# A change to a kernel

A Trainium2 kernel in Tile. Each change is traced through the code before it is run; then its result is given, and at the end why.

## The inputs

From the reference program:

~~~python
D_MODEL = 2048
BATCH = 1
SEQ = 256
DEPTH = 1
N_ATT_HEADS = 8
HEAD_DIM = 128
ATT_WIDTH = N_ATT_HEADS * HEAD_DIM
MOBA_BLOCK = 256
MOBA_TOPK = 3
Q_CHUNK = 128
N_SGU_GROUPS = 8
SGU_GROUP_DIM = 128
SGU_WIDTH = N_SGU_GROUPS * SGU_GROUP_DIM
SGU_CHUNK = 128
IN_SPLITS = (ATT_WIDTH, ATT_WIDTH, ATT_WIDTH, ATT_WIDTH,
             SGU_WIDTH, SGU_WIDTH, SGU_WIDTH,
             D_MODEL, D_MODEL)
IN_WIDTH = 4 * ATT_WIDTH + 3 * SGU_WIDTH + 2 * D_MODEL
EPS = 1e-6
NEG_INF = -1e30
kernel_name = "hybrid_moba_gmlp_gated_layer"
_drawn_inputs = setup_inputs
def setup_inputs(seed: int = 0) -> dict:
    key = jax.random.key(seed)
    ks = jax.random.split(key, 12)
    f32 = jnp.float32
    x = jax.random.normal(ks[0], (BATCH, SEQ, D_MODEL), f32)
    norm_g = 1.0 + 0.02 * jax.random.normal(ks[1], (DEPTH, D_MODEL), f32)
    w_in = jax.random.normal(ks[2], (DEPTH, D_MODEL, IN_WIDTH), f32) * D_MODEL ** -0.5
    q_norm_g = 1.0 + 0.02 * jax.random.normal(ks[3], (DEPTH, HEAD_DIM), f32)
    k_norm_g = 1.0 + 0.02 * jax.random.normal(ks[4], (DEPTH, HEAD_DIM), f32)
    sgu_norm_g = 1.0 + 0.02 * jax.random.normal(ks[5], (DEPTH, SGU_GROUP_DIM), f32)
    w_spatial = jax.random.normal(ks[6], (DEPTH, N_SGU_GROUPS, SGU_CHUNK, SGU_CHUNK), f32) * SGU_CHUNK ** -0.5
    b_spatial = 1.0 + 0.1 * jax.random.normal(ks[7], (DEPTH, N_SGU_GROUPS, SGU_CHUNK), f32)
    w_proj_a = jax.random.normal(ks[8], (DEPTH, ATT_WIDTH, D_MODEL), f32) * ATT_WIDTH ** -0.5
    w_proj_b = jax.random.normal(ks[9], (DEPTH, SGU_WIDTH, D_MODEL), f32) * SGU_WIDTH ** -0.5
    w_out = jax.random.normal(ks[10], (DEPTH, D_MODEL, D_MODEL), f32) * D_MODEL ** -0.5
    return {"x": x, "norm_g": norm_g, "w_in": w_in, "q_norm_g": q_norm_g,
            "k_norm_g": k_norm_g, "sgu_norm_g": sgu_norm_g, "w_spatial": w_spatial,
            "b_spatial": b_spatial, "w_proj_a": w_proj_a, "w_proj_b": w_proj_b,
            "w_out": w_out}
def setup_inputs(seed=0):
    import zlib
    import numpy as np
    out = dict(_drawn_inputs(seed))
    spreads = {}
    factors = {'norm_g': 6.342, 'q_norm_g': 8.0, 'k_norm_g': 8.0, 'sgu_norm_g': 8.0, 'b_spatial': 2.845}
    for name, (base, spread) in spreads.items():
        noise = np.random.default_rng([zlib.crc32(name.encode()), seed]).standard_normal(out[name].shape)
        drawn = base * np.exp(spread * noise) if base else spread * noise
        out[name] = __import__('jax').numpy.asarray(drawn.astype(out[name].dtype))
    for name, factor in factors.items():
        out[name] = (out[name] * factor).astype(out[name].dtype)
    return out
~~~

## The kernel

This version passes the check below.

~~~python
from contextlib import ExitStack
import numpy as np
import concourse.bacc as bacc
import concourse.bass as bass
import concourse.tile as tile
from concourse import mybir
from concourse.bass_utils import run_bass_kernel_spmd
from concourse.masks import make_identity
from concourse._compat import with_exitstack
F32 = mybir.dt.float32
F32R = mybir.dt.float32r
BF16 = mybir.dt.bfloat16
U8 = mybir.dt.uint8
AF = mybir.ActivationFunctionType
ALU = mybir.AluOpType
AX = mybir.AxisListType
P = 128
S = 256
D = 2048
KT = D // P
H = 8
EPS = 1e-6
NEG_INF = -1e30
ATT_SCALE = P ** -0.5
WORDS = 2048
B = 512
COLS = {"q": 0, "k": 1024, "v": 2048, "za": 3072, "ub": 4096, "vb": 5120, "zb": 6144,
        "ga": 7168, "gb": 9216}
SK = (0, 1, 2, 3)
MIXED = (4, 5, 0, 1, 6, 2, 3, 7)
LATE = (5, 6, 0, 1, 2, 3, 4, 7)
GATE = (5, 0, 1, 6, 2, 3, 4, 7)
OUT = ((0, 1, 4, 2, 5, 3, 6, 7), (4, 0, 1, 5, 2, 3, 6, 7))
PLAIN = (0, 1, 2, 3, 4, 5, 6, 7)
GATE6 = (6, 0, 1, 2, 3, 4, 5, 7)
ORDER = {"vb": (4, 5, 6, 0, 1, 2, 3, 7)}
FIVE = ("g",)
SIX = ()
SCRATCH = ("vb", "ub", "zb", "g", "out")
NVEC = KT + 2 + H
def sevens(name, c):
    return SK + (4, 5)[:2 if name == "g" and c in SIX else name in FIVE]
def schedule():
    s = []
    def quad(name, c, order):
        s.extend(("quad", name, c, kp, n) for n, kp in enumerate(order))
    quad("q", 0, PLAIN)
    for name in ("k", "v", "za", "vb", "ub", "zb"):
        quad(name, 0, ORDER.get(name, MIXED))
    for c in range(4):
        quad("g", c, GATE6 if c in SIX else GATE)
        s.extend(("proj", "proj", c, q, q) for q in range(4))
    for c in range(2):
        quad("out", c, OUT[c])
    return s
@with_exitstack
def hybrid_layer_kernel(
    ctx: ExitStack,
    tc: tile.TileContext,
    w: bass.AP,
    xT: bass.AP,
    x: bass.AP,
    wsT: bass.AP,
    sg: bass.AP,
    out: bass.AP,
):
    nc = tc.nc
    G = schedule()
    NG = len(G)
    const = ctx.enter_context(tc.tile_pool(name="const", bufs=1))
    big = ctx.enter_context(tc.tile_pool(name="big", bufs=10))
    unit = ctx.enter_context(tc.tile_pool(name="unit", bufs=10))
    wpool = ctx.enter_context(tc.tile_pool(name="wpool", bufs=6))
    small = ctx.enter_context(tc.tile_pool(name="small", bufs=4))
    psum = ctx.enter_context(tc.tile_pool(name="psum", bufs=1, space=bass.MemoryType.PSUM))
    dram = ctx.enter_context(tc.tile_pool(name="dram", bufs=1, space=bass.MemoryType.DRAM))
    def slot(dtype, name):
        return big.tile([P, WORDS], dtype, tag="big", name=name)
    def u(name, dtype=F32):
        return unit.tile([P, B], dtype, tag="u", name=name)
    def bank(b, name):
        return psum.tile([P, B], F32, tag=f"b{b}", name=name)
    def f(ap):
        return ap.bitcast(F32)
    engines = (mybir.EngineType.SP, mybir.EngineType.Pool, mybir.EngineType.Activation, mybir.EngineType.DVE,
               mybir.EngineType.PE)
    ctx.enter_context(tc.manual_schedule(engines=set(engines)))
    raw, wh, wl, th, tl = {}, {}, {}, {}, {}
    pre = {}
    ring = [dram.tile([P, B], F32, tag=f"ring{n}", name=f"ring{n}") for n in range(10)]
    def strassen(i):
        if i >= NG or G[i][0] != "quad" or G[i][1] == G[0][1]:
            return False
        return G[i][3] in sevens(*G[i][1:3])
    def load_piece(i, a, b):
        nc.sync.dma_start(raw[i][:, a:b], w[i, :, a:b])
    def new_raw(i):
        raw[i] = wpool.tile([P, WORDS], F32, tag="raw", bufs=4, name=f"raw{i}")
    def pre_copy(i):
        if i < NG and strassen(i) and G[i][1] in SCRATCH:
            pre[i] = ring[len(pre) % len(ring)]
            nc.sync.dma_start(pre[i], w[i, :, 0:B])
    def pre_sum(i):
        if i in pre:
            nc.gpsimd.dma_start(pre[i], w[i, :, B:2 * B], accum_op=ALU.add)
    def load(i, pieces=1):
        if i >= NG:
            return
        new_raw(i)
        if i in pre:
            nc.sync.dma_start(raw[i][:, 0:B], pre[i])
            load_piece(i, B, WORDS)
            return
        n = WORDS // pieces
        for a in range(pieces):
            load_piece(i, a * n, (a + 1) * n)
    def halve(h, l, r):
        nc.scalar.copy(h, r)
        nc.vector.tensor_tensor(l, r, f(h), op=ALU.subtract)
    def split(i, pieces=1, js=None, mid=(), late=()):
        def run(hook):
            for fn, a in hook:
                fn(*a)
        if i >= NG:
            run(mid)
            run(late)
            return
        r = raw[i]
        if not strassen(i):
            if i not in wh:
                wh[i] = wpool.tile([P, WORDS], F32R, tag="wh", bufs=3, name=f"wh{i}")
                wl[i] = wpool.tile([P, WORDS], F32R, tag="wl", bufs=3, name=f"wl{i}")
            n = WORDS // pieces
            for j in js or range(pieces):
                sl = slice(j * n, (j + 1) * n)
                halve(wh[i][:, sl], wl[i][:, sl], r[:, sl])
            run(mid)
            run(late)
            return
        t = wpool.tile([P, 3 * B], F32, tag="t", bufs=1, name=f"t{i}")
        wh[i] = wpool.tile([P, WORDS], F32R, tag="wh", bufs=3, name=f"wh{i}")
        wl[i] = wpool.tile([P, WORDS], F32R, tag="wl", bufs=3, name=f"wl{i}")
        th[i] = wpool.tile([P, 3 * B], F32R, tag="th", bufs=3, name=f"th{i}")
        tl[i] = wpool.tile([P, 3 * B], F32R, tag="tl", bufs=2, name=f"tl{i}")
        T1, T2, T3 = (t[:, a * B:(a + 1) * B] for a in range(3))
        if i in pre:
            nc.scalar.copy(wh[i], r)
            run(mid)
        else:
            nc.scalar.copy(wh[i][:, B:], r[:, B:])
            run(mid)
            nc.vector.tensor_tensor(r[:, 0:B], r[:, 0:B], r[:, B:2 * B], op=ALU.add)
            nc.scalar.copy(wh[i][:, 0:B], r[:, 0:B])
        nc.vector.tensor_tensor(T2, r[:, 0:B], r[:, 2 * B:3 * B], op=ALU.add)
        nc.vector.tensor_tensor(T1, T2, r[:, B:2 * B], op=ALU.subtract)
        nc.vector.tensor_tensor(T3, T2, r[:, 3 * B:], op=ALU.add)
        nc.scalar.copy(th[i], t)
        run(late)
        nc.vector.tensor_tensor(wl[i], r, f(wh[i]), op=ALU.subtract)
        nc.vector.tensor_tensor(tl[i], t, f(th[i]), op=ALU.subtract)
    X = {}
    def heads(ap):
        return ap.rearrange("p (h d) -> p h d", d=P)
    xv = u("xv")
    vec0 = xv[:, 0:NVEC]
    vec = const.tile([P, NVEC], F32, name="vec")
    xt = [slot(F32, f"xt{i}").rearrange("p (k t) -> p k t", t=S) for i in range(2)]
    xh, xl = [], []
    def load_x(p0, p1):
        nc.sync.dma_start(xt[p0 // 8][:, p0 % 8:(p1 - 1) % 8 + 1, :],
                          xT[:, NVEC + p0 * S:NVEC + p1 * S].rearrange("p (k t) -> p k t", t=S))
    new_raw(0)
    nc.sync.dma_start(xv[:, 0:NVEC + S], xT[:, 0:NVEC + S])
    load_piece(0, 0, B)
    load_piece(0, B, 2 * B)
    load_x(1, 2)
    load_piece(0, 2 * B, WORDS)
    load_x(2, 4)
    load(1, pieces=2)
    load_x(4, 8)
    load(2, pieces=2)
    load_x(8, 10)
    load(3, pieces=2)
    load_x(10, 12)
    load_x(12, 16)
    xn = [slot(F32, f"xnat{m}") for m in range(2)]
    def load_nat():
        for m in range(2):
            nc.sync.dma_start(xn[m], x[m * P:(m + 1) * P, :])
    for i in range(2):
        xh.append(slot(F32R, f"xuh{i}").rearrange("p (k t) -> p k t", t=S))
        xl.append(slot(F32R, f"xul{i}").rearrange("p (k t) -> p k t", t=S))
    warm = unit.tile([P, B], BF16, tag="u", name="warm")
    nc.vector.memset(warm, 0.0)
    ps_w = bank(0, "ps_w")
    for _ in range(8):
        nc.tensor.matmul(ps_w, warm[:, 0:P], warm, start=True, stop=True)
    def split_x(kp, js=None):
        i, a = kp // 4, 2 * (kp % 4)
        for j in js or range(2):
            src = xv[:, NVEC:NVEC + S] if kp + j == 0 else xt[i][:, a + j, :]
            nc.scalar.activation(xt[i][:, a + j, :], src, AF.Copy, scale=vec0[:, 2 * kp + j:2 * kp + j + 1])
        sl = slice(a + js[0], a + js[0] + 1) if js else slice(a, a + 2)
        src = xt[i][:, sl, :]
        nc.scalar.copy(xh[i][:, sl, :], src)
        nc.vector.tensor_tensor(xl[i][:, sl, :], src, f(xh[i][:, sl, :]), op=ALU.subtract)
    ident = const.tile([P, P], F32, name="ident")
    make_identity(nc, ident)
    mhalf = const.tile([P, 8], F32, name="mhalf")
    nc.gpsimd.memset(mhalf[:, 0:4], -0.5)
    ninf = mhalf[:, 4:5]
    nc.gpsimd.memset(ninf, NEG_INF)
    tri_f = u("tri_f").rearrange("p (h t) -> p h t", t=P)
    nc.gpsimd.memset(tri_f, 1.0)
    nc.gpsimd.affine_select(out=tri_f, in_=tri_f, pattern=[[0, 4], [1, P]], base=0,
                            channel_multiplier=-1, compare_op=ALU.is_gt, fill=0.0)
    tri = const.tile([P, 4, P], U8, name="tri")
    nc.gpsimd.tensor_copy(tri, tri_f)
    gain = const.tile([P, P], F32, name="gain")
    def load_mix():
        X["ws"] = [u(f"ws{c}") for c in range(2)]
        for c in range(2):
            t = heads(X["ws"][c])
            nc.sync.dma_start(t, wsT[:, 4 * c:4 * c + 4, :])
        nc.sync.dma_start(gain, bass.AP(tensor=sg.tensor, offset=sg.offset, ap=[[0, P], [1, P]]))
    def causal_mix():
        for c in range(2):
            t = heads(X["ws"][c])
            nc.gpsimd.affine_select(out=t, in_=t, pattern=[[0, 4], [1, P]], base=0,
                                    channel_multiplier=-1, compare_op=ALU.is_ge, fill=0.0)
    rstd = const.tile([P, 2], F32, name="rstd")
    ssum = const.tile([P, 2], F32, name="ssum")
    def rsqrt(dst, src, n, count):
        ms = small.tile([P, 8], F32, tag="ms", name="ms")
        nc.vector.tensor_scalar(ms[:, :n], src, 1.0 / count, EPS, op0=ALU.mult, op1=ALU.add)
        nc.gpsimd.tensor_tensor(dst, ms[:, :n], mhalf[:, :n], op=ALU.pow)
    def stats():
        for m in range(2):
            nc.scalar.activation(xn[m], xn[m], AF.Square, accum_out=ssum[:, m:m + 1])
        rsqrt(rstd, ssum, 2, D)
    def spare(t):
        return t.rearrange("p (k h) t -> p k h t", h=2)[:, :, 0, P:]
    def forms_4():
        Fs = u("F4").rearrange("p (a k t) -> p a k t", a=4, t=P)
        four_forms(Fs, xt[1][:, 0:2, :])
        X["F4"] = Fs[:, :, 0]
    F5h, F5l = (const.tile([P, B], F32R, name=n).rearrange("p (a k t) -> p a k t", a=4, t=P) for n in ("F5h", "F5l"))
    def forms_5():
        Fs = u("F5").rearrange("p (a k t) -> p a k t", a=4, t=P)
        four_forms(Fs, xt[1][:, 2:4, :])
        nc.scalar.copy(F5h, Fs)
        nc.vector.tensor_tensor(F5l, Fs, f(F5h), op=ALU.subtract)
    def halves_4():
        nc.scalar.copy(spare(xh[0]), X["F4"])
        nc.vector.tensor_tensor(spare(xl[0]), X["F4"], f(spare(xh[0])), op=ALU.subtract)
    def forms(src, name):
        Fs = slot(F32, f"F{name}").rearrange("p (a k t) -> p a k t", a=4, t=P)
        four_forms(Fs, src)
        X["F", name] = Fs
    def four_forms(Fs, src):
        X4 = src.rearrange("p (k h) t -> p k h t", h=2)
        a11, a12, a21, a22 = X4[:, :, 0, 0:P], X4[:, :, 1, 0:P], X4[:, :, 0, P:], X4[:, :, 1, P:]
        F = [Fs[:, a] for a in range(4)]
        nc.vector.tensor_tensor(F[0], a22, a21, op=ALU.subtract)
        nc.vector.scalar_tensor_tensor(F[1], F[0], -1.0, a11, op0=ALU.mult, op1=ALU.subtract)
        nc.vector.tensor_tensor(F[2], a11, a21, op=ALU.subtract)
        nc.vector.tensor_tensor(F[3], a12, F[1], op=ALU.add)
    def halves_f(name):
        Fh = X["Fh", name] = slot(F32R, f"Fh{name}").rearrange("p (a k t) -> p a k t", a=4, t=P)
        Fl = X["Fl", name] = slot(F32R, f"Fl{name}").rearrange("p (a k t) -> p a k t", a=4, t=P)
        nc.scalar.copy(Fh, X["F", name])
        nc.vector.tensor_tensor(Fl, X["F", name], f(Fh), op=ALU.subtract)
    def three(acc, hi, lo, bh, bl, start, stop, first=False):
        order = ((lo, bh), (hi, bh), (hi, bl))
        if first:
            order = ((hi, bh), (lo, bh), (hi, bl))
        for n, (a, b) in enumerate(order):
            nc.tensor.matmul(acc, a, b, start=(start and n == 0), stop=(stop and n == 2))
    BLK = {"12": 0, "11": 1, "22": 2, "21": 3}
    def direct(L, hs, ls, i, kp, start, stop):
        t, a = kp // 4, 2 * (kp % 4)
        order = [(c, kh) for c in range(4) for kh in range(2)]
        if i == 0:
            order = [(c, kh) for kh in range(2) for col in (1, 0) for c in (col, 2 + col)]
        for c, kh in order:
            r, col = c // 2, c % 2
            hi = hs[t][:, a + kh, r * P:(r + 1) * P]
            lo = ls[t][:, a + kh, r * P:(r + 1) * P]
            o = BLK[f"{kh + 1}{col + 1}"] * B
            three(L[c], hi, lo, wh[i][:, o:o + B], wl[i][:, o:o + B], start[c == 3] and kh == 0, stop and kh == 1,
                  first=(i == 0))
    def seven(E, L, i, kp, first, last, started, hs, ls, Fh, Fl):
        a = 2 * (kp % 4)
        def A(kh, r):
            return hs[kp // 4][:, a + kh, r * P:(r + 1) * P], ls[kp // 4][:, a + kh, r * P:(r + 1) * P]
        def Fm(n):
            if G[i][1] != "out" and kp == 4:
                return spare(hs[0])[:, n], spare(ls[0])[:, n]
            if G[i][1] != "out" and kp == 5:
                return F5h[:, n, 0], F5l[:, n, 0]
            return Fh[:, n, kp % 4, :], Fl[:, n, kp % 4, :]
        def W(b):
            o = BLK[b] * B
            return wh[i][:, o:o + B], wl[i][:, o:o + B]
        def T(n):
            if n == 0:
                return W("12")
            return th[i][:, (n - 1) * B:n * B], tl[i][:, (n - 1) * B:n * B]
        for acc, (hi, lo), (bh, bl) in ((L[0], A(1, 0), W("21")), (L[1], Fm(3), W("22")), (E[0], A(0, 0), W("11")),
                                       (E[3], Fm(0), T(0)), (E[2], Fm(2), T(1)), (E[1], Fm(1), T(2)),
                                       (L[2], A(1, 1), T(3))):
            three(acc, hi, lo, bh, bl, first if any(acc is e for e in E) else not started, last and any(acc is e for e in E))
    def early(E, name, res=None):
        c11, h, c22, c12 = (u(f"{name}_{n}") for n in ("c11", "h", "c22", "c12"))
        nc.scalar.copy(c11, E[0])
        nc.vector.tensor_tensor(h, E[1], c11, op=ALU.add)
        nc.vector.tensor_tensor(c12, E[3], h, op=ALU.add)
        nc.vector.tensor_tensor(h, E[2], h, op=ALU.add)
        nc.vector.tensor_tensor(c22, E[3], h, op=ALU.add)
        if res:
            for t, r, op in ((c11, res[0], ALU.add), (c12, res[1], ALU.subtract), (h, res[2], ALU.add),
                             (c22, res[3], ALU.subtract)):
                nc.vector.tensor_tensor(t, t, r, op=op)
        return c11, c12, h, c22
    def final_one(L, e, j, sl=slice(0, B)):
        nc.vector.tensor_tensor(e[j][:, sl], L[j][:, sl], e[j][:, sl], op=ALU.subtract if j % 2 else ALU.add)
    def final(L, e):
        for j in range(4):
            final_one(L, e, j)
        c11, c12, h, c22 = e
        return [[c11, c12], [h, c22]]
    QUARTERS = ((0, 0), (1, 0), (0, 1), (1, 1))
    def squares(name, n):
        m, c = QUARTERS[n]
        C = X[name][m][c]
        ss = X["ss", name, n] = small.tile([P, 4], F32, tag="ss", bufs=8, name="ss")
        junk = u("junk")
        scale = rstd[:, m:m + 1] if name == "k" else 1.0
        for h in range(4):
            nc.scalar.activation(junk[:, h * P:(h + 1) * P], C[:, h * P:(h + 1) * P], AF.Square,
                                 scale=scale, accum_out=ss[:, h:h + 1])
    def root(name, n):
        X["rs", name, n] = small.tile([P, 4], F32, tag="rs", bufs=8, name="rs")
        rsqrt(X["rs", name, n], X["ss", name, n], 4, P)
    def norm(name, n):
        m, c = QUARTERS[n]
        C = X[name][m][c]
        rs = X["rs", name, n]
        if name == "k":
            nc.scalar.activation(rs, rs, AF.Copy, scale=rstd[:, m:m + 1])
        for h in range(4):
            sl = C[:, h * P:(h + 1) * P]
            nc.scalar.activation(sl, sl, AF.Copy, scale=rs[:, h:h + 1])
        if name == "vb":
            t = heads(C)
            nc.vector.tensor_tensor(t, t, gain[:, None, :].to_broadcast([P, 4, P]), op=ALU.mult)
    def func(name, fn):
        for m in range(2):
            for c in range(2):
                nc.scalar.activation(X[name][m][c], X[name][m][c], fn, scale=rstd[:, m:m + 1])
    def transpose4(b, src, name):
        ps = bank(b, name)
        for h in range(4):
            nc.tensor.transpose(ps[:, h * P:(h + 1) * P], src[:, h * P:(h + 1) * P], ident)
        return ps.rearrange("p (h t) -> p h t", t=P)
    def turn_qk(name, banks):
        dst = X[name + "T"] = slot(F32, name + "T").rearrange("p (h t) -> p h t", t=S)
        col = KT + (0 if name == "q" else 1)
        for n, (m, c) in enumerate(((0, 0), (1, 0), (0, 1), (1, 1))):
            ps = transpose4(banks[n], X[name][m][c], f"ps_{name}T{m}{c}")
            nc.scalar.activation(dst[:, 4 * c:4 * c + 4, m * P:(m + 1) * P], ps, AF.Copy, scale=vec[:, col:col + 1])
    def score(banks):
        X["S1"] = slot(F32, "S1").rearrange("p (h t) -> p h t", t=S)
        for hg in range(2):
            X["S0", hg] = u(f"S0{hg}").rearrange("p (h t) -> p h t", t=P)
        qT, kT = X["qT"], X["kT"]
        n = 0
        for hg in range(2):
            for c, b in ((0, 0), (1, 0), (1, 1)):
                ps = bank(banks[n % 4], f"ps_s{c}{hg}{b}")
                n += 1
                for h in range(4):
                    nc.tensor.matmul(ps[:, h * P:(h + 1) * P], qT[:, 4 * hg + h, c * P:(c + 1) * P],
                                     kT[:, 4 * hg + h, b * P:(b + 1) * P], start=True, stop=True)
                pv = ps.rearrange("p (h t) -> p h t", t=P)
                dst = X["S0", hg] if c == 0 else X["S1"][:, 4 * hg:4 * hg + 4, b * P:(b + 1) * P]
                nc.scalar.copy(dst, pv)
                if b == c:
                    nc.vector.copy_predicated(dst, tri, ninf[:, None, :].to_broadcast([P, 4, P]))
    def scores(hg, c):
        return X["S0", hg] if c == 0 else X["S1"][:, 4 * hg:4 * hg + 4, :]
    def soft_max(hg):
        for c in range(2):
            mx = small.tile([P, 4], F32, tag="mx", name="mx")
            nc.vector.reduce_max(mx, scores(hg, c), axis=AX.X)
            nm = X["nm", c, hg] = small.tile([P, 4], F32, tag="nm", name="nm")
            nc.vector.tensor_scalar_mul(nm, mx, -ATT_SCALE)
    def soft_exp(hg):
        for c in range(2):
            s = scores(hg, c)
            sm = X["sm", c, hg] = small.tile([P, 4], F32, tag="sm", name="sm")
            for h in range(4):
                nc.scalar.activation(s[:, h, :], s[:, h, :], AF.Exp, bias=X["nm", c, hg][:, h:h + 1],
                                     scale=ATT_SCALE, accum_out=sm[:, h:h + 1])
    def soft_sum(hg):
        for c in range(2):
            rc = X["rc", c, hg] = small.tile([P, 4], F32, tag="rc", bufs=4, name="rc")
            nc.vector.reciprocal(rc, X["sm", c, hg])
    def turn_p(hg, banks):
        pt = X["PT", hg] = slot(F32, f"PT{hg}")[:, 0:12 * P].rearrange("p (n h t) -> p n h t", n=3, t=P)
        for n, (c, b) in enumerate(((0, 0), (1, 0), (1, 1))):
            s = scores(hg, c)
            ps = bank(banks[n], f"ps_p{hg}{n}")
            for h in range(4):
                nc.tensor.transpose(ps[:, h * P:(h + 1) * P], s[:, h, b * P:(b + 1) * P], ident)
            nc.scalar.activation(pt[:, n], ps.rearrange("p (h t) -> p h t", t=P), AF.Copy, scale=rstd[:, b:b + 1])
    def attend(hg, banks):
        v, pt = X["v"], X["PT", hg]
        for c in range(2):
            ps = bank(banks[c], f"ps_a{hg}{c}")
            for h in range(4):
                sl = slice(h * P, (h + 1) * P)
                nc.tensor.matmul(ps[:, sl], pt[:, c, h, :], v[0][hg][:, sl], start=True, stop=(c == 0))
                if c == 1:
                    nc.tensor.matmul(ps[:, sl], pt[:, 2, h, :], v[1][hg][:, sl], start=False, stop=True)
            za = X["za"][c][hg]
            for h in range(4):
                sl = slice(h * P, (h + 1) * P)
                nc.scalar.activation(za[:, sl], za[:, sl], AF.Copy, scale=X["rc", c, hg][:, h:h + 1])
            with tc.high_priority():
                nc.vector.tensor_tensor(za, ps, za, op=ALU.mult)
    def mix(banks):
        for c in range(2):
            for m in range(2):
                vn = X["vb"][m][c]
                ps = bank(banks[2 * c + m], f"ps_m{c}{m}")
                for j in range(4):
                    sl = slice(j * P, (j + 1) * P)
                    nc.tensor.matmul(ps[:, sl], X["ws"][c][:, sl], vn[:, sl], start=True, stop=True)
                for j in range(4):
                    sl = slice(j * P, (j + 1) * P)
                    g = KT + 2 + 4 * c + j
                    nc.scalar.activation(vn[:, sl], ps[:, sl], AF.Identity, bias=vec[:, g:g + 1])
    def spatial():
        for m in range(2):
            for c in range(2):
                nc.vector.tensor_tensor(X["ub"][m][c], X["ub"][m][c], X["vb"][m][c], op=ALU.mult)
    def gate_b():
        for m in range(2):
            for c in range(2):
                nc.vector.tensor_tensor(X["zb"][m][c], X["zb"][m][c], X["ub"][m][c], op=ALU.mult)
    def halves(dst_h, dst_l, ps):
        nc.scalar.copy(dst_h, ps)
        nc.vector.tensor_tensor(dst_l, ps, f(dst_h), op=ALU.subtract)
    def turn_z(name, banks):
        X[name + "h"] = slot(F32R, name + "h").rearrange("p (k t) -> p k t", t=S)
        X[name + "l"] = slot(F32R, name + "l").rearrange("p (k t) -> p k t", t=S)
        for n, (m, c) in enumerate(((0, 0), (1, 0), (0, 1), (1, 1))):
            ps = transpose4(banks[n % len(banks)], X[name][m][c], f"ps_{name}{m}{c}")
            d = (slice(None), slice(4 * c, 4 * c + 4), slice(m * P, (m + 1) * P))
            halves(X[name + "h"][d], X[name + "l"][d], ps)
    def turn_m(c, banks):
        i = c % 2
        for a in ("mh", "ml") + (("mf",) if i == 0 else ()):
            if (a, i) not in X:
                X[a, i] = slot(F32 if a == "mf" else F32R, f"{a}{i}").rearrange("p (k t) -> p k t", t=S)
        for m in range(2):
            ps = transpose4(banks[m % len(banks)], X["m", c][m], f"ps_mT{c}{m}")
            d = (slice(None), slice(c // 2, 8, 2), slice(m * P, (m + 1) * P))
            if i == 0:
                nc.scalar.copy(X["mf", i][d], ps)
            if c == 0 and m == 1:
                continue
            halves(X["mh", i][d], X["ml", i][d], ps)
    def merge(c, Y):
        g = X["g", c]
        for m in range(2):
            nc.vector.tensor_tensor(g[m][0], Y[m], g[m][0], op=ALU.mult)
        for m in range(2):
            nc.vector.tensor_tensor(g[m][1], Y[2 + m], g[m][1], op=ALU.mult)
            nc.vector.tensor_tensor(g[m][0], g[m][0], g[m][1], op=ALU.add)
        X["m", c] = [g[0][0], g[1][0]]
    def mm_rows(acc, hl, i, kts, k0, first, last, by_row=False):
        order = [(kk, m) for kk in range(4) for m in range(2)]
        if by_row:
            order = [(kk, m) for m in range(2) for kk in range(4)]
        for kk, m in order:
            hi, lo = hl(k0 + kk, m)
            three(acc[m], hi, lo, wh[i][:, kk * B:(kk + 1) * B], wl[i][:, kk * B:(kk + 1) * B],
                  first and kk == 0, last and kk == 3)
    xres = {}
    def load_res(c):
        xres[c] = [u(f"xres{c}{j}") for j in range(4)]
        for j, t in enumerate(xres[c]):
            m, o = j // 2, (2 * c + j % 2) * B
            nc.scalar.dma_start(t, x[m * P:(m + 1) * P, o:o + B])
    def post_out(c, L, e):
        for j in range(4):
            m, o = j // 2, (2 * c + j % 2) * B
            pieces = 2 if (c, j) == (1, 3) else 1
            n = B // pieces
            for a in range(pieces):
                sl = slice(a * n, (a + 1) * n)
                final_one(L, e, j, sl)
                nc.sync.dma_start(out[m * P:(m + 1) * P, o + a * n:o + (a + 1) * n], e[j][:, sl])
    first = {}
    for i, g in enumerate(G):
        first.setdefault((g[1], g[2]), i)
    later = {}
    def at(i, fn, *a, when="post"):
        later.setdefault((i, when), []).append((fn, a))
    free = {}
    def aux(fn, *a, n0=0, n1=4):
        fn(*a, free["banks"][n0:n1])
    i0 = first["q", 0]
    at(i0 + 3, load_nat)
    at(i0 + 4, lambda: nc.scalar.copy(vec, vec0))
    at(i0 + 4, forms_4)
    at(i0 + 4, forms_5)
    at(i0 + 5, lambda: forms(xt[0], "x"))
    at(i0 + 5, stats)
    at(i0 + 6, halves_f, "x")
    at(i0 + 8, halves_4)
    def normalise(name, i):
        for n in range(4):
            at(i + n, squares, name, n)
            at(i + 1 + n, root, name, n)
            at(i + 2 + n, norm, name, n)
    i0 = first["k", 0]
    normalise("q", i0 + 1)
    i0 = first["v", 0]
    at(i0 + 0, turn_qk, "q", None)
    normalise("k", i0 + 1)
    i0 = first["za", 0]
    at(i0 + 0, turn_qk, "k", None)
    at(i0 + 1, score, None)
    for hg in range(2):
        at(i0 + 2 + hg, soft_max, hg)
        at(i0 + 3 + hg, soft_exp, hg, when="mid")
        at(i0 + 4 + hg, soft_sum, hg)
    i0 = first["vb", 0]
    at(i0 + 0, turn_p, 0, None)
    at(i0 + 0, func, "za", AF.Silu, when="mid")
    at(i0 + 1, turn_p, 1, None)
    at(i0 + 1, attend, 0, None)
    at(i0 + 2, attend, 1, None)
    at(i0 + 3, load_mix)
    i0 = first["ub", 0]
    at(i0 + 0, turn_z, "za", None)
    at(i0 + 0, causal_mix)
    at(i0 + 1, func, "vb", AF.Gelu_apprx_tanh, when="mid")
    normalise("vb", i0 + 2)
    i0 = first["zb", 0]
    at(i0 + 0, mix, None)
    at(i0 + 1, func, "ub", AF.Gelu_apprx_tanh, when="mid")
    at(i0 + 2, spatial)
    i0 = first["g", 0]
    at(i0 + 1, func, "zb", AF.Silu, when="mid")
    at(i0 + 5, gate_b)
    at(first["proj", 0] + 0, turn_z, "zb", "late")
    i0 = first["proj", 3]
    at(i0 + 0, turn_m, 0, "L01")
    at(i0 + 1, turn_m, 2, "L23")
    at(i0 + 2, lambda: forms(X["mf", 0], "m"), when="pre")
    at(i0 + 2, halves_f, "m", when="pre")
    at(i0 + 2, turn_m, 1, "L01")
    i0 = first["out", 0]
    at(i0 + 0, turn_m, 3, "L3")
    at(i0 + 2, load_res, 0)
    at(first["out", 1] - 1, load_res, 1)
    split_x(0, [0])
    split(0, 4, [0])
    split(0, 4, [1])
    split_x(0, [1])
    split(0, 4, [2])
    split(0, 4, [3])
    for kp in range(1, 4):
        split_x(kp)
        if kp < 2:
            split(kp, 4)
    def fac(name):
        if name == "out":
            return [X.get(("mh", i)) for i in range(2)], [X.get(("ml", i)) for i in range(2)]
        return xh, xl
    def direct22(i):
        return any(not strassen(j) for j in range(i - G[i][4], i))
    SOON = {first["proj", 3] + 3}
    E, L = [0, 2, 4, 3], [1, 5, 6, 7]
    e = None
    def take(i, when):
        return later.pop((i, when), [])
    def run(todo):
        for fn, a in todo:
            a = list(a)
            if a and fn in (turn_qk, score, turn_p, attend, turn_z, mix, turn_m):
                if a[-1] is None:
                    a[-1] = list(E)
                    if fn is turn_p and a[0] == 1:
                        a[-1] = [E[3], E[0], E[1]]
                    if fn is attend:
                        a[-1] = E[2 * a[0]:]
                elif a[-1] == "late":
                    a[-1] = E[2:4] + L[0:2]
                elif a[-1] == "L01":
                    a[-1] = L[0:2]
                elif a[-1] == "L23":
                    a[-1] = L[2:4]
                elif a[-1] == "L3":
                    a[-1] = L[3:4]
            fn(*a)
    for i, (kind, name, c, kp, n) in enumerate(G):
        if i:
            load(i + 3)
        pre_copy(i + 11)
        pre_sum(i + 8)
        plain = i < 8
        done = []
        if kind == "quad":
            if n == 0:
                if i and G[i - 1][0] == "quad":
                    E, L = L, E
                Lt = [bank(b, f"acc_{name}{c}_{j}") for j, b in enumerate(L[:3])]
                Et, begun = None, False
            if len(Lt) == 3 and (plain or not strassen(i)):
                Lt.append(bank(L[3], f"acc_{name}{c}_3"))
            if strassen(i) and Et is None:
                Et = [bank(b, f"seven_{name}{c}_{j}") for j, b in enumerate(E)]
            if strassen(i):
                left = [j for j in range(i + 1, i + 8 - n) if strassen(j)]
                f8 = "m" if name == "out" else "x"
                seven(Et, Lt, i, kp, not begun, not left, n > 0, *fac(name), X["Fh", f8], X["Fl", f8])
                begun = True
                if not left:
                    done.append(("early", Et, f"{name}{c}", xres.get(c) if name == "out" else None))
            else:
                direct(Lt, *fac(name), i, kp, (n == 0, not direct22(i)), n == 7)
            if n == 7:
                done.append(("quad", Lt))
        elif kind == "proj":
            if n % 2 == 0:
                Y = (Y if n else []) + [bank(E[n + m], f"y{n}_{c}{m}") for m in range(2)]
            z = ("za", "zb")[n // 2]
            def hl(k, m):
                return (X[z + "h"][:, k, m * P:(m + 1) * P], X[z + "l"][:, k, m * P:(m + 1) * P])
            mm_rows(Y[n // 2 * 2:], hl, i, None, 4 * (n % 2), n % 2 == 0, n % 2 == 1)
            if n == 3:
                done.append(("proj", Y))
        def evacuate(i=i, name=name, c=c, plain=plain, done=done):
            nonlocal e
            for what, *a in done:
                if what == "early":
                    e = early(*a)
                elif what == "proj":
                    merge(c, *a)
                elif plain:
                    X[name] = [[u(f"{name}{m}{j}") for j in range(2)] for m in range(2)]
                    for j in range(4):
                        nc.scalar.activation(X[name][j // 2][j % 2], a[0][j], AF.Copy, scale=rstd[:, j // 2:j // 2 + 1])
                elif name == "out":
                    post_out(c, a[0], e)
                elif name == "g":
                    X["g", c] = final(a[0], e)
                    for m in range(2):
                        for j in range(2):
                            nc.scalar.activation(X["g", c][m][j], X["g", c][m][j], AF.Sigmoid, scale=rstd[:, m:m + 1])
                else:
                    X[name] = final(a[0], e)
        run(take(i, "pre"))
        soon = i in SOON
        split(i + 2, 2 if i < 2 else 1, mid=take(i, "mid"), late=[(evacuate, ())] if soon else ())
        if i < 4:
            split_x(i + 4)
        if not soon:
            evacuate()
        run(take(i, "post"))
def weight_stream(w_in, w_proj_a, w_proj_b, w_out):
    g = []
    wi = w_in.reshape(KT, P, -1)
    wo = w_out.reshape(KT, P, -1)
    pa = w_proj_a.reshape(8, P, -1)
    pb = w_proj_b.reshape(8, P, -1)
    for kind, name, c, kp, n in schedule():
        if kind == "quad":
            if name == "g":
                c0 = [COLS["ga"] + c * B, COLS["gb"] + c * B]
            elif name == "out":
                c0 = [2 * c * B, (2 * c + 1) * B]
            else:
                c0 = [COLS[name], COLS[name] + B]
            src = wo if name == "out" else wi
            blk = {f"{a + 1}{b + 1}": src[kp + 8 * a, :, c0[b]:c0[b] + B] for a in range(2) for b in range(2)}
            g.append(np.concatenate([blk["12"], blk["11"], blk["22"], blk["21"]], axis=1))
        else:
            q = n % 2
            g.append((pa, pb)[n // 2][4 * q:4 * q + 4, :, c * B:(c + 1) * B].transpose(1, 0, 2).reshape(P, WORDS))
    return np.ascontiguousarray(np.stack(g))
def kernel(x, norm_g, w_in, q_norm_g, k_norm_g, sgu_norm_g, w_spatial, b_spatial,
           w_proj_a, w_proj_b, w_out):
    x = np.asarray(x)
    xs = x[0]
    pair = [kp + 8 * h for kp in range(8) for h in range(2)]
    ins = {
        "w": weight_stream(*(np.asarray(a)[0] for a in (w_in, w_proj_a, w_proj_b, w_out))),
        "xT": np.ascontiguousarray(np.concatenate(
            [np.asarray(norm_g)[0].reshape(KT, P)[pair].T, np.asarray(q_norm_g)[0][:, None],
             np.asarray(k_norm_g)[0][:, None], np.asarray(b_spatial)[0].T,
             xs.reshape(S, KT, P)[:, pair].transpose(2, 1, 0).reshape(P, KT * S)], axis=1)),
        "x": np.ascontiguousarray(xs),
        "wsT": np.ascontiguousarray(np.asarray(w_spatial)[0].transpose(2, 0, 1)),
        "sg": np.ascontiguousarray(np.asarray(sgu_norm_g)[0]),
    }
    nc = bacc.Bacc("TRN2", target_bir_lowering=False, num_devices=1, dynamic_dma_scratch_size=1024)
    args = [nc.dram_tensor(f"in_{n}", a.shape, mybir.dt.from_np(a.dtype), kind="ExternalInput").ap()
            for n, a in ins.items()]
    args.append(nc.dram_tensor("out_0", (S, D), F32, kind="ExternalOutput").ap())
    with tile.TileContext(nc) as tc:
        hybrid_layer_kernel(tc, *args)
    r = run_bass_kernel_spmd(nc, [{f"in_{n}": a for n, a in ins.items()}], core_ids=[0])
    return r.results[0]["out_0"].reshape(x.shape)
~~~

## The check

Each version is built for the chip and then run in the instruction-level simulator with its race detector on. The run must end, and the outputs must be finite and agree with the reference within bounds. A version can fail by a data race, a semaphore race, a deadlock, NaN or inf, wrong values, a read of memory that it has not written, or a refusal by the build. The simulator fills memory that was never written with NaN and refuses most reads of bytes that still belong to an earlier tile. Tile gives a tile its slot at its first write; tiles of one tag take their slots in the order in which the code first writes them, while other ready work may be reordered; a deadlock over slots is found when the kernel is built.

## Change 1, to the kernel above

~~~diff
--- before.py
+++ after.py
@@ -1,3 +1,4 @@
+import inspect
 from contextlib import ExitStack
 import numpy as np
 import concourse.bacc as bacc
@@ -30,7 +31,7 @@
 MIXED = (4, 5, 0, 1, 6, 2, 3, 7)
 LATE = (5, 6, 0, 1, 2, 3, 4, 7)
 GATE = (5, 0, 1, 6, 2, 3, 4, 7)
-OUT = ((0, 1, 4, 2, 5, 3, 6, 7), (4, 0, 1, 5, 2, 3, 6, 7))
+OUT = ((0, 1, 2, 4, 3, 5, 6, 7), (4, 0, 1, 5, 2, 3, 6, 7))
 PLAIN = (0, 1, 2, 3, 4, 5, 6, 7)
 GATE6 = (6, 0, 1, 2, 3, 4, 5, 7)
 ORDER = {"vb": (4, 5, 6, 0, 1, 2, 3, 7)}
@@ -254,6 +255,7 @@
         nc.scalar.copy(spare(xh[0]), X["F4"])
         nc.vector.tensor_tensor(spare(xl[0]), X["F4"], f(spare(xh[0])), op=ALU.subtract)
     def forms(src, name):
+        src = xt[0] if src == "x" else X[src, 0]
         Fs = slot(F32, f"F{name}").rearrange("p (a k t) -> p a k t", a=4, t=P)
         four_forms(Fs, src)
         X["F", name] = Fs
@@ -265,11 +267,12 @@
         nc.vector.scalar_tensor_tensor(F[1], F[0], -1.0, a11, op0=ALU.mult, op1=ALU.subtract)
         nc.vector.tensor_tensor(F[2], a11, a21, op=ALU.subtract)
         nc.vector.tensor_tensor(F[3], a12, F[1], op=ALU.add)
-    def halves_f(name):
+    def halves_h(name):
         Fh = X["Fh", name] = slot(F32R, f"Fh{name}").rearrange("p (a k t) -> p a k t", a=4, t=P)
+        nc.scalar.copy(Fh, X["F", name])
+    def halves_l(name):
         Fl = X["Fl", name] = slot(F32R, f"Fl{name}").rearrange("p (a k t) -> p a k t", a=4, t=P)
-        nc.scalar.copy(Fh, X["F", name])
-        nc.vector.tensor_tensor(Fl, X["F", name], f(Fh), op=ALU.subtract)
+        nc.vector.tensor_tensor(Fl, X["F", name], f(X["Fh", name]), op=ALU.subtract)
     def three(acc, hi, lo, bh, bl, start, stop, first=False):
         order = ((lo, bh), (hi, bh), (hi, bl))
         if first:
@@ -366,8 +369,9 @@
     def turn_qk(name, banks):
         dst = X[name + "T"] = slot(F32, name + "T").rearrange("p (h t) -> p h t", t=S)
         col = KT + (0 if name == "q" else 1)
-        for n, (m, c) in enumerate(((0, 0), (1, 0), (0, 1), (1, 1))):
-            ps = transpose4(banks[n], X[name][m][c], f"ps_{name}T{m}{c}")
+        ps = [transpose4(banks[n], X[name][m][c], f"ps_{name}T{m}{c}") for n, (m, c) in enumerate(QUARTERS)]
+        yield
+        for (m, c), ps in zip(QUARTERS, ps):
             nc.scalar.activation(dst[:, 4 * c:4 * c + 4, m * P:(m + 1) * P], ps, AF.Copy, scale=vec[:, col:col + 1])
     def score(banks):
         X["S1"] = slot(F32, "S1").rearrange("p (h t) -> p h t", t=S)
@@ -408,11 +412,15 @@
             nc.vector.reciprocal(rc, X["sm", c, hg])
     def turn_p(hg, banks):
         pt = X["PT", hg] = slot(F32, f"PT{hg}")[:, 0:12 * P].rearrange("p (n h t) -> p n h t", n=3, t=P)
+        PS = []
         for n, (c, b) in enumerate(((0, 0), (1, 0), (1, 1))):
             s = scores(hg, c)
-            ps = bank(banks[n], f"ps_p{hg}{n}")
+            PS.append(bank(banks[n], f"ps_p{hg}{n}"))
             for h in range(4):
-                nc.tensor.transpose(ps[:, h * P:(h + 1) * P], s[:, h, b * P:(b + 1) * P], ident)
+                nc.tensor.transpose(PS[n][:, h * P:(h + 1) * P], s[:, h, b * P:(b + 1) * P], ident)
+        yield
+        for n, (c, b) in enumerate(((0, 0), (1, 0), (1, 1))):
+            ps = PS[n]
             nc.scalar.activation(pt[:, n], ps.rearrange("p (h t) -> p h t", t=P), AF.Copy, scale=rstd[:, b:b + 1])
     def attend(hg, banks):
         v, pt = X["v"], X["PT", hg]
@@ -430,13 +438,17 @@
             with tc.high_priority():
                 nc.vector.tensor_tensor(za, ps, za, op=ALU.mult)
     def mix(banks):
+        PS = []
+        for n, (m, c) in enumerate(QUARTERS):
+            ps = bank(banks[n], f"ps_m{c}{m}")
+            for j in range(4):
+                sl = slice(j * P, (j + 1) * P)
+                nc.tensor.matmul(ps[:, sl], X["ws"][c][:, sl], X["vb"][m][c][:, sl], start=True, stop=True)
+            PS.append(ps)
+        yield
         for c in range(2):
             for m in range(2):
-                vn = X["vb"][m][c]
-                ps = bank(banks[2 * c + m], f"ps_m{c}{m}")
-                for j in range(4):
-                    sl = slice(j * P, (j + 1) * P)
-                    nc.tensor.matmul(ps[:, sl], X["ws"][c][:, sl], vn[:, sl], start=True, stop=True)
+                vn, ps = X["vb"][m][c], PS[2 * c + m]
                 for j in range(4):
                     sl = slice(j * P, (j + 1) * P)
                     g = KT + 2 + 4 * c + j
@@ -455,17 +467,19 @@
     def turn_z(name, banks):
         X[name + "h"] = slot(F32R, name + "h").rearrange("p (k t) -> p k t", t=S)
         X[name + "l"] = slot(F32R, name + "l").rearrange("p (k t) -> p k t", t=S)
-        for n, (m, c) in enumerate(((0, 0), (1, 0), (0, 1), (1, 1))):
-            ps = transpose4(banks[n % len(banks)], X[name][m][c], f"ps_{name}{m}{c}")
+        ps = [transpose4(banks[n], X[name][m][c], f"ps_{name}{m}{c}") for n, (m, c) in enumerate(QUARTERS)]
+        yield
+        for (m, c), ps in zip(QUARTERS, ps):
             d = (slice(None), slice(4 * c, 4 * c + 4), slice(m * P, (m + 1) * P))
             halves(X[name + "h"][d], X[name + "l"][d], ps)
-    def turn_m(c, banks):
+    def turn_m(c, ms, banks):
         i = c % 2
         for a in ("mh", "ml") + (("mf",) if i == 0 else ()):
             if (a, i) not in X:
                 X[a, i] = slot(F32 if a == "mf" else F32R, f"{a}{i}").rearrange("p (k t) -> p k t", t=S)
-        for m in range(2):
-            ps = transpose4(banks[m % len(banks)], X["m", c][m], f"ps_mT{c}{m}")
+        PS = [transpose4(b, X["m", c][m], f"ps_mT{c}{m}") for m, b in zip(ms, banks)]
+        yield
+        for m, ps in zip(ms, PS):
             d = (slice(None), slice(c // 2, 8, 2), slice(m * P, (m + 1) * P))
             if i == 0:
                 nc.scalar.copy(X["mf", i][d], ps)
@@ -517,9 +531,10 @@
     at(i0 + 4, lambda: nc.scalar.copy(vec, vec0))
     at(i0 + 4, forms_4)
     at(i0 + 4, forms_5)
-    at(i0 + 5, lambda: forms(xt[0], "x"))
+    at(i0 + 5, forms, "x", "x")
     at(i0 + 5, stats)
-    at(i0 + 6, halves_f, "x")
+    at(i0 + 6, halves_h, "x")
+    at(i0 + 6, halves_l, "x")
     at(i0 + 8, halves_4)
     def normalise(name, i):
         for n in range(4):
@@ -559,13 +574,15 @@
     at(i0 + 5, gate_b)
     at(first["proj", 0] + 0, turn_z, "zb", "late")
     i0 = first["proj", 3]
-    at(i0 + 0, turn_m, 0, "L01")
-    at(i0 + 1, turn_m, 2, "L23")
-    at(i0 + 2, lambda: forms(X["mf", 0], "m"), when="pre")
-    at(i0 + 2, halves_f, "m", when="pre")
-    at(i0 + 2, turn_m, 1, "L01")
+    at(i0 - 1, turn_m, 0, (0, 1), "E23")
+    at(i0 + 0, turn_m, 2, (0, 1), "L01")
+    at(i0 + 1, forms, "mf", "m")
+    at(i0 + 2, halves_h, "m", when="mid")
+    at(i0 + 2, halves_l, "m")
+    at(i0 + 2, turn_m, 1, (0, 1), "L23")
     i0 = first["out", 0]
-    at(i0 + 0, turn_m, 3, "L3")
+    at(i0 + 0, turn_m, 3, (0,), "L3")
+    at(i0 + 1, turn_m, 3, (1,), "L3")
     at(i0 + 2, load_res, 0)
     at(first["out", 1] - 1, load_res, 1)
     split_x(0, [0])
@@ -589,7 +606,7 @@
     e = None
     def take(i, when):
         return later.pop((i, when), [])
-    def run(todo):
+    def run(todo, i):
         for fn, a in todo:
             a = list(a)
             if a and fn in (turn_qk, score, turn_p, attend, turn_z, mix, turn_m):
@@ -601,13 +618,21 @@
                         a[-1] = E[2 * a[0]:]
                 elif a[-1] == "late":
                     a[-1] = E[2:4] + L[0:2]
+                elif a[-1] == "E23":
+                    a[-1] = E[2:4]
                 elif a[-1] == "L01":
                     a[-1] = L[0:2]
                 elif a[-1] == "L23":
                     a[-1] = L[2:4]
                 elif a[-1] == "L3":
                     a[-1] = L[3:4]
-            fn(*a)
+            rest = fn(*a)
+            if inspect.isgenerator(rest):
+                next(rest)
+                if fn in (turn_qk, turn_z, turn_m):
+                    at(i + 1, next, rest, None, when="mid")
+                else:
+                    next(rest, None)
     for i, (kind, name, c, kp, n) in enumerate(G):
         if i:
             load(i + 3)
@@ -660,19 +685,17 @@
                     post_out(c, a[0], e)
                 elif name == "g":
                     X["g", c] = final(a[0], e)
-                    for m in range(2):
-                        for j in range(2):
-                            nc.scalar.activation(X["g", c][m][j], X["g", c][m][j], AF.Sigmoid, scale=rstd[:, m:m + 1])
+                    at(i + 1, func, ("g", c), AF.Sigmoid, when="mid")
                 else:
                     X[name] = final(a[0], e)
-        run(take(i, "pre"))
+        run(take(i, "pre"), i)
         soon = i in SOON
         split(i + 2, 2 if i < 2 else 1, mid=take(i, "mid"), late=[(evacuate, ())] if soon else ())
         if i < 4:
             split_x(i + 4)
         if not soon:
             evacuate()
-        run(take(i, "post"))
+        run(take(i, "post"), i)
 def weight_stream(w_in, w_proj_a, w_proj_b, w_out):
     g = []
     wi = w_in.reshape(KT, P, -1)
~~~

### Trace

1. Hunks in order.
- `import inspect`.
- `OUT[0]` becomes (0,1,2,4,3,5,6,7): order of kp in quad "out" 0.
- `forms` resolves `src` by name (`xt[0]` or `X["mf",0]`).
- `halves_f` splits into `halves_h` (ScalarE, tag big) and `halves_l` (VectorE, tag big).
- `turn_qk`, `turn_p`, `mix`, `turn_z`, `turn_m` become generators: PE part, `yield`, evacuation. `turn_m` gains `ms`.
- Schedule: `turn_m` 0 and 2 one step earlier (banks E23, L01), `turn_m` 1 on L23, `turn_m` 3 split by row on L3.
- `run` defers the rest of `turn_qk`, `turn_z`, `turn_m` to "mid" of step i+1.
- The gate Sigmoid moves to "mid" of i+1 through `func`.

2. Indices. q 0-7, k 8, v 16, za 24, vb 32, ub 40, zb 48. g0 56-63, proj0 64-67, g1 68-75, proj1 76-79, g2 80-87, proj2 88-91, g3 92-99, proj3 100-103, out0 104-111, out1 112-119. A step's order in the code: matmuls, pre, `split(i+2)` with mid, `split_x`, evacuate, post. Both paths of `split` call `run(mid)` once, and `next(rest, None)` is a legal `fn(*a)`.

3. `turn_p` and `mix` are resumed at once. `mix`: `PS[n]` follows QUARTERS ((0,0),(1,0),(0,1),(1,1)), so n = 2c+m, matching `PS[2*c+m]`. All matmuls read `vb` before the evacuation overwrites it. `turn_p` uses three distinct banks for either hg. Closed.

4. `turn_qk` q: post 16, rest mid 17. Banks are the E of quad v. MIXED puts kp 4, 5 first; for v `sevens` is SK, so n=0,1 are direct and `Et` is made at step 18. The evacuation at mid 17 precedes it. k: post 24, rest mid 25, `score` at post 25 reads kT after that. The norms of q end at 9+2+3 = 14, k at 22. No conflict.

5. `turn_z` za: post 40, rest mid 41, `Et` of ub at 42. `turn_z` zb: post 64 on `E[2:4]+L[0:2]`, rest mid 65. Y at n=0 takes E[0], E[1]; at step 66 it takes E[2], E[3] and reads zbh, zbl, written at mid 65. L was evacuated by `final` at 63. The four banks are distinct, so dropping the modulo is harmless.

6. Sigmoid. `func(("g",c), ...)` indexes `X[("g",c)]`, the key set at evacuate 63, 75, 87, 99. It runs at mid 64, 76, 88, 100; `merge` reads the gates at 67, 79, 91, 103. `at(i+1)` is registered before `take(i+1,"mid")`. The scale is `rstd[:, m]` as before.

7. `turn_m` 0 at post 99 on E[2:4]. g3 order GATE (5,0,1,6,2,3,4,7): strassen kp 0-4, last at n=6, step 98, where `early` reads the E banks. The transposes follow at 99; rest at mid 100. Proj3 Y uses E[0:2] at 100 and E[2:4] at 102. `X["m",0]` was set at 67. The banks are free in time.

8. `turn_m` 2 at post 100 on L[0:2], evacuated by `final` at 99. Rest at mid 101. `mf` slices: c=0 writes k 0,2,4,6; c=2 writes k 1,3,5,7, both rows. `forms("mf","m")` at post 101 reads a fully written `mf`. `halves_h` mid 102, `halves_l` post 102; first use at 104. `turn_m` 1 at post 102 on L[2:4], rest mid 103. `Lt` of out0 is made at 104 on L[:3], with no swap since step 103 is "proj". L[2] is evacuated by then.

9. Out0 order: n0 kp0, n1 kp1, n2 kp2, n3 kp4, n4 kp3, n5 kp5, n6 kp6, n7 kp7, at steps 104-111. `turn_m` 3 row 0: post 104, rest mid 105. Row 1: post 105 on L[3], a new tile after the row 0 evacuation; rest mid 106. `Lt[3]` takes L[3] at the first direct step, 107. Earlier, kp4 ran at n=2; the reorder leaves room for the later evacuation. What does kp4 read? `hs[1][:, 0:2]`: k0 from c=1 (mid 103), k1 from c=3 (mid 105, 106). Written before 107.

10. Does anything read the skipped `mh0` slice (c=0, m=1)? `seven` uses A(1,0), A(0,0), A(1,1): kh=0 with r=1 is never read, and kp 0-3 are all strassen. `early` for out0 fires at the last strassen step, kp3 at n=4, step 108; `load_res(0)` at post 106 precedes it. `direct22(107)`: steps 104-106 are strassen, so start for `L[3]` is True; at 109 step 107 is direct, so False. `started` is n>0. `weight_stream` uses the same `schedule()`. Flags are consistent.

11. Three strassen steps in a row (104, 105, 106), tag `tl` bufs=2, `th` bufs=3. `tl[i+2]` is written in step i after matmuls i are in the code, needing `tl[i]` released by those matmuls. vb's order (…0,1,2,3) has four in a row under the same counts, and the slot needed is held only by earlier code. Closed.

12. Tag big, 10 slots, near step 100. Live: xh0, xh1, xl0, xl1, Fhx, Flx (last read in g3), zah, zal, zbh, zbl: ten. xh and xl last read at step 99 (kp7 reads index 1); xh0, xl0 last at step 98 (`spare`, kp4); Fhx, Flx at 97. All six free after matmuls 99. First writes: mf0, mh0, ml0 at mid 100; Fm post 101; Fhm mid 102; that is five, Flm post 102 six. mh1, ml1 at mid 103 need two more: zah, zal end at matmuls 101, mf0 after `forms`. Enough.

13. Earlier big traffic. qT first written at mid 17, kT mid 25: later than before, so no extra pressure, with six persistent plus qT, kT, S1 and PT0 at 32 as the tenth; qT, kT end at `score`. zah, zal first at mid 41, after PT and S1 are done. No shortage.

14. Tag u, 10 slots. Deferred evacuation holds source tiles no longer: transposes still read them in the same post. For q at 16: q four, k four. Late phase: m tiles hold two each for c=0,1,2: six, plus g3's `early` four at step 98: ten. `X["m",0]` is now released at 99, `X["m",2]` at 100, 1 at 102, all no later than before. m3 row 1 is held to 105; xres0 at 106, out0 early at 108. Comfortable.

15. Order within each engine under `manual_schedule`. Could code order form a cycle? Every slot shown above is released by an instruction earlier in the code than the first write that needs it, so in-order queues cannot wait in a ring. One check: step 103 is in SOON, `evacuate` runs in `late`, after mid. `merge(3)` reads Y and g3; `turn_m` 3 follows at 104. Step 105 is strassen; mid 103 runs within it before `late`. Fine.

16. PSUM tag order. Each deferred `ps` tile is written at post i, read at mid i+1; is a tile of the same bank first written by matmuls of i+1? Step 17, 25, 41: L only. Step 65: E[0:2]. Step 100: E[0:2] against E[2:4]. Step 101: E[0:2] against L01. Step 103: E[2:4] against L23. Step 105, 106: L[:3] and E against L3. None collide. `turn_p` at post 32 and `mix` at post 48 are immediate; at 48 `norm` vb ends at 42+2+3 = 47.

17. Step 5-6: `forms("x","x")` reads `xt[0]`, as before; `halves_h` then `halves_l` keep the former order. In `run`, `fn in (...)` is False for these, `rest` is None. The removed blocks held no manual waits.

18. Weighing. No fault found. The arithmetic is unchanged: ScalarE table switches are placed by the compiler, and out0 accumulates in a different order only. The riskiest new access is the second `turn_m` 3 on L[3], evacuated at mid 106, just before `Lt.append(bank(L[3], ...))` at step 107; the new `OUT[0]` closes it. A residual risk is a slot deadlock found at build. The forecast is a pass.

Verdict before the run: it passes the check (chance of passing: 88 in 100).

### Result

The version passed the check.

## Why change 1 passed

A near version read memory that it had not written, or went out of bounds:

~~~text
RuntimeError: Attempt to read data for sbuf tensor mf0_4409 (id: 597) accessed memory that's potentially conflicting with
  - Flx_442 (line 79, id: 59)
~~~

From that version to this one:

~~~diff
--- before.py
+++ after.py
@@ -256,4 +256,5 @@
         nc.vector.tensor_tensor(spare(xl[0]), X["F4"], f(spare(xh[0])), op=ALU.subtract)
     def forms(src, name):
+        src = xt[0] if src == "x" else X[src, 0]
         Fs = slot(F32, f"F{name}").rearrange("p (a k t) -> p a k t", a=4, t=P)
         four_forms(Fs, src)
@@ -267,9 +268,10 @@
         nc.vector.tensor_tensor(F[2], a11, a21, op=ALU.subtract)
         nc.vector.tensor_tensor(F[3], a12, F[1], op=ALU.add)
-    def halves_f(name):
+    def halves_h(name):
         Fh = X["Fh", name] = slot(F32R, f"Fh{name}").rearrange("p (a k t) -> p a k t", a=4, t=P)
+        nc.scalar.copy(Fh, X["F", name])
+    def halves_l(name):
         Fl = X["Fl", name] = slot(F32R, f"Fl{name}").rearrange("p (a k t) -> p a k t", a=4, t=P)
-        nc.scalar.copy(Fh, X["F", name])
-        nc.vector.tensor_tensor(Fl, X["F", name], f(Fh), op=ALU.subtract)
+        nc.vector.tensor_tensor(Fl, X["F", name], f(X["Fh", name]), op=ALU.subtract)
     def three(acc, hi, lo, bh, bl, start, stop, first=False):
         order = ((lo, bh), (hi, bh), (hi, bl))
@@ -530,7 +532,8 @@
     at(i0 + 4, forms_4)
     at(i0 + 4, forms_5)
-    at(i0 + 5, lambda: forms(xt[0], "x"))
+    at(i0 + 5, forms, "x", "x")
     at(i0 + 5, stats)
-    at(i0 + 6, halves_f, "x")
+    at(i0 + 6, halves_h, "x")
+    at(i0 + 6, halves_l, "x")
     at(i0 + 8, halves_4)
     def normalise(name, i):
@@ -572,9 +575,10 @@
     at(first["proj", 0] + 0, turn_z, "zb", "late")
     i0 = first["proj", 3]
-    at(i0 + 0, turn_m, 0, (0, 1), "L01")
-    at(i0 + 1, turn_m, 2, (0, 1), "L23")
-    at(i0 + 2, lambda: forms(X["mf", 0], "m"), when="pre")
-    at(i0 + 2, halves_f, "m", when="pre")
-    at(i0 + 2, turn_m, 1, (0, 1), "L01")
+    at(i0 - 1, turn_m, 0, (0, 1), "E23")
+    at(i0 + 0, turn_m, 2, (0, 1), "L01")
+    at(i0 + 1, forms, "mf", "m")
+    at(i0 + 2, halves_h, "m", when="mid")
+    at(i0 + 2, halves_l, "m")
+    at(i0 + 2, turn_m, 1, (0, 1), "L23")
     i0 = first["out", 0]
     at(i0 + 0, turn_m, 3, (0,), "L3")
@@ -615,4 +619,6 @@
                 elif a[-1] == "late":
                     a[-1] = E[2:4] + L[0:2]
+                elif a[-1] == "E23":
+                    a[-1] = E[2:4]
                 elif a[-1] == "L01":
                     a[-1] = L[0:2]
@@ -624,5 +630,8 @@
             if inspect.isgenerator(rest):
                 next(rest)
-                at(i + 1, next, rest, None, when="mid")
+                if fn in (turn_qk, turn_z, turn_m):
+                    at(i + 1, next, rest, None, when="mid")
+                else:
+                    next(rest, None)
     for i, (kind, name, c, kp, n) in enumerate(G):
         if i:
~~~

The tightest place is `mf0`, the slot that `forms` reads whole. With `turn_m` a generator, its `nc.scalar.copy(X["mf", i][d], ps)` runs only in "mid" of the next step. The slices are `slice(c // 2, 8, 2)`: c=0 writes k 0,2,4,6, and c=2 writes k 1,3,5,7.

In the near version `turn_m` 2 started at post 101, so its copies came at mid 102. `forms(X["mf", 0], "m")` ran at "pre" of 102, before `split` runs mid. `four_forms` reads `a12` and `a22` from the odd k, which no line had yet written under `mf0`. Those bytes still belonged to `Flx`, the earlier tile in that slot of tag big, as the message names. The message gives no instruction; the reader is likely `F[0] = a22 - a21`. The original kernel was safe because `turn_m` 2 copied at once in post 101.

The rule comes from the code order and the checker's refusal: Tile orders a read only after writes traced before it. This version holds through `at(i0 + 0, turn_m, 2, (0, 1), "L01")`, evacuated at mid 101, and `at(i0 + 1, forms, "mf", "m")` at post 101. `turn_m` 0 moves to E23, free since `early` at 98. Chip behaviour: not run.

The trace in hindsight. Step 8 decided it, with steps 7 and 16 clearing the banks; step 18 ranked the L[3] reuse above it.

Steps rechecked:
- Step 11, "vb's order (…0,1,2,3) has four in a row" holds. Step 15's "Step 105 is strassen" holds too: `OUT[0]` gives step 105 kp1, which is strassen; `split(105)` is what runs in step 103.
- Step 12, "xh0, xl0 last at step 98", "Fhx, Flx at 97": these hold.
- Step 14, "m tiles hold two each… six, plus four: ten": holds.



The build settles the slot-deadlock doubt. Step 15 assumed what `manual_schedule` does, which is not printed. Step 18's compiler-placed table loads rest on the Trainium skill, "ScalarE: Activation LUTs", which states that the compiler back end puts a load before each activation that needs one.

To carry over. When an evacuation is deferred to a later hook, list every reader of its destination and check that each reader's step and phase (pre, mid, post) still comes after the deferred write of every slice it reads.
